# A change to a kernel

A Trainium2 kernel in raw Bass. Each change is traced through the code before it is run; then its result is given, and at the end why.

## The inputs

From the reference program:

~~~python
D_MODEL = 1024
BATCH = 1
SEQ = 1024
DEPTH = 2
DEC_BATCH = 1
DEC_SEQ = 512
PAST_LEN = 128
GRID_W = 64
Q_BLOCK = 128
EPS = 1e-6
ROPE_THETA = 10000.0
NEG_INF = -1e30
A_HEADS = 8
A_HEAD_DIM = 64
DILATED_CONFIGS = ((128, 1), (512, 4), (2048, 16))
MLA_HEADS = 8
MLA_Q_RANK = 256
MLA_KV_RANK = 128
MLA_NOPE_DIM = 64
MLA_ROPE_DIM = 32
MLA_V_DIM = 64
C_HEADS = 16
C_KV_HEADS = 4
C_HEAD_DIM = 64
A_WIDTH = A_HEADS * A_HEAD_DIM
B_WIDTH = MLA_HEADS * MLA_V_DIM
AB_WIDTH = A_WIDTH + B_WIDTH
SPLIT_AB = list(np.cumsum([A_WIDTH, A_WIDTH, A_WIDTH, MLA_Q_RANK, MLA_KV_RANK, MLA_ROPE_DIM]))
IN_AB = 3 * A_WIDTH + MLA_Q_RANK + MLA_KV_RANK + MLA_ROPE_DIM + AB_WIDTH
C_WIDTH = C_HEADS * C_HEAD_DIM
C_KV_WIDTH = C_KV_HEADS * C_HEAD_DIM
SPLIT_C = list(np.cumsum([C_WIDTH, C_KV_WIDTH, C_KV_WIDTH]))
IN_C = C_WIDTH + 2 * C_KV_WIDTH + C_WIDTH
N_EVEN_LAYERS = (DEPTH + 1) // 2
N_ODD_LAYERS = DEPTH // 2
kernel_name = "hybrid_dilated_mla_axial_gqa_encoder"
def setup_inputs(seed: int = 0) -> dict:
    key = jax.random.key(seed)
    ks = jax.random.split(key, 16)
    def w(k, shape, fan_in):
        return jax.random.normal(k, shape, jnp.float32) * (fan_in ** -0.5)
    def gain(k, shape):
        return 1.0 + 0.05 * jax.random.normal(k, shape, jnp.float32)
    return {
        "x_prompt": jax.random.normal(ks[0], (BATCH, SEQ, D_MODEL), jnp.float32),
        "x_sample": jax.random.normal(ks[1], (DEC_BATCH, DEC_SEQ, D_MODEL), jnp.float32),
        "norm_pre": gain(ks[2], (DEPTH, D_MODEL)),
        "norm_post": gain(ks[3], (DEPTH, D_MODEL)),
        "w_in_ab": w(ks[4], (N_EVEN_LAYERS, D_MODEL, IN_AB), D_MODEL),
        "mla_q_norm": gain(ks[5], (N_EVEN_LAYERS, MLA_Q_RANK)),
        "w_uq": w(ks[6], (N_EVEN_LAYERS, MLA_Q_RANK, MLA_HEADS * (MLA_NOPE_DIM + MLA_ROPE_DIM)), MLA_Q_RANK),
        "mla_kv_norm": gain(ks[7], (N_EVEN_LAYERS, MLA_KV_RANK)),
        "w_ukv": w(ks[8], (N_EVEN_LAYERS, MLA_KV_RANK, MLA_HEADS * (MLA_NOPE_DIM + MLA_V_DIM)), MLA_KV_RANK),
        "w_out_ab": w(ks[9], (N_EVEN_LAYERS, AB_WIDTH, D_MODEL), AB_WIDTH),
        "w_in_c": w(ks[10], (N_ODD_LAYERS, D_MODEL, IN_C), D_MODEL),
        "c_q_norm": gain(ks[11], (N_ODD_LAYERS, C_HEAD_DIM)),
        "c_k_norm": gain(ks[12], (N_ODD_LAYERS, C_HEAD_DIM)),
        "w_out_c": w(ks[13], (N_ODD_LAYERS, C_WIDTH, D_MODEL), C_WIDTH),
    }
def setup_inputs(seed=0):
    import zlib
    import numpy as np
    out = dict(_drawn_inputs(seed))
    spreads = {}
    factors = {'mla_q_norm': 3.33}
    for name, (base, spread) in spreads.items():
        noise = np.random.default_rng([zlib.crc32(name.encode()), seed]).standard_normal(out[name].shape)
        drawn = base * np.exp(spread * noise) if base else spread * noise
        out[name] = __import__('jax').numpy.asarray(drawn.astype(out[name].dtype))
    for name, factor in factors.items():
        out[name] = (out[name] * factor).astype(out[name].dtype)
    return out
~~~

## The kernel

This version passes the check below. Parts that the changes do not touch are left out, as marked.

~~~python
import itertools
from contextlib import ExitStack
from dataclasses import dataclass
from typing import Callable
import concourse.bass as bass
from concourse import mybir
F32 = mybir.dt.float32
F32R = mybir.dt.float32r
ALU = mybir.AluOpType
ACT = mybir.ActivationFunctionType
AX_X = mybir.AxisListType.X
P = 128
# ... lines 13 to 15 left out
T = SEQ + DEC
CH = 512
NC = T // CH
TT = T // P
# ... lines 20 to 72 left out
class Projection:
# ... lines 74 to 81 left out
    gates: int
# ... lines 83 to 85 left out
    gates_stored: Callable
def bank_of(n, first, count):
    return n % 6 if n < first else (3, 2, 0, 1, 4)[(count - 1 - n) % 5]
def entry(nc, ar, S, A, gpre, gpost, ones, epst, sc, base, acc, sums):
    tiles = [("latent", t) for t in range(3)] + [("rope key", 0)] + [("qA", t) for t in range(4)] + [
        ("kA", t) for t in range(4)]
    gates = [("gate", t) for t in range(KT)]
    W = [("x", t, 8, D) for t in range(12)] + [("values", u % 4, 2, D) for u in range(8)] + [
        ("uq", 0, 2, D), ("uq rope", 0, 2, 512), ("ukv", 0, 1, D)] + [("x", 12 + t, 8, D) for t in range(8)]
    V0, L0, G0 = 12, 20, 23
    U = [(tiles[t], t, c) for c in range(NC) for t in range(2)]
# ... lines 97 to 107 stand in the diff
    first_unit = {}
    for n, (_, w, _) in enumerate(U):
        first_unit.setdefault(w, n)
    for h in range(2):
        for q in range(4):
            first_unit[V0 + 4 * h + q] = first_unit[V0 + 4 * h + 3]
    last_unit = {w: max([n for n in range(N) if U[n][1] == w], default=0) for w in range(len(W))}
    for h in range(2):
        for q in range(3):
            last_unit[V0 + 4 * h + q] = first_unit[V0 + 4 * h] - 1
    begins = [[w for w in range(len(W)) if first_unit[w] == n] for n in range(N)]
# ... lines 119 to 124 stand in the diff
    for n in range(N):
        if kind[n] in ("qA", "kA", "value", "qB", "kB", "vB"):
            order.append(n)
        if n - LAG in ropes:
            order.append(n - LAG)
    place = {n: i for i, n in enumerate(order)}
    late = [n for n in order if kind[n] in ("qA", "kA") or n in ropes]
    WIDE = place[kind.index("qB")]
    def stage_of(i):
        return i % 4 if i < WIDE else (i - WIDE) % 6
    def uses(i):
        return sum(stage_of(j) == stage_of(i) for j in range(i))
    STAT = [(c, q) for c in range(NC) for q in range(2)]
    STAT0 = 14
    scale_b = float(HD + ROPE) ** -0.5
    x_in = [[ar.sem(f"e_x_in{c}_{k}") for k in range(0, KT, 2)] for c in range(NC)]
# ... lines 141 to 145 left out
    mm_done, acc_read = ar.sem("e_mm_done"), ar.sem("e_acc_read")
    l_sq, l_add, l_norm, l_hi, l_lo = (ar.sem(f"e_l_{n}") for n in ("sq", "add", "norm", "hi", "lo"))
    hi_done, lo_done = ar.sem("e_hi"), ar.sem("e_lo")
# ... lines 149 to 169 left out
    rtok = at("rtok", [P, TT], F32, SMALL)
# ... lines 171 to 173 left out
    def bank(n):
        return acc[bank_of(n, gate0, N)]
    def last_user(b, n=N):
        return max((m for m in range(n) if bank_of(m, gate0, N) == b), default=-1)
# ... lines 178 to 186 left out
    def gain_of(w):
# ... lines 188 to 190 left out
        return gpre[0][:, 2 * u:2 * u + 2] if name == "values" else g_lat[:, 0:2] if nk == 2 else g_lat[:, 2:3]
    def sync(sp, between):
        def load(w):
# ... lines 194 to 199 left out
            elif name == "values":
# ... lines 201 to 212 left out
        def store(n):
            name, j = U[n][0]
            c, i = U[n][2], place[n]
            if n in late:
                sp.wait_ge(lo_done, late.index(n) + 1)
            else:
                sp.wait_ge(acc_read, n + 1)
            for part, st in (("hi", sh), ("lo", sl)):
                src = st[stage_of(i)][rows(n), :]
                if name in ("value", "vB"):
                    dst = S["vA" if name == "value" else "vB", part][:, c, :]
                elif name in ("qA", "kA") and c < 2:
                    dst = sides(S[name, part][j * P:(j + 1) * P, 0:SEQ])[:, :, c * 256:c * 256 + 256]
                    src = sides(src)
                elif name == "rope key":
                    dst = S["krB", part][:, cols(c)]
                else:
                    dst = S[name, part][j * P:(j + 1) * P, cols(c)]
                sp.dma_start(dst, src).then_inc(stored[stage_of(i)], 16)
        def store_gate(g):
            n = gated_units[g]
            t, c = U[n][0][1], U[n][2]
            sp.wait_ge(g_mul, g + 1)
            sp.dma_start(S["gate0"][t * P:(t + 1) * P, cols(c)], ta[g % 3][:]).then_inc(g_stored[g % 3], 16)
# ... lines 237 to 247 left out
        for n in range(N):
# ... lines 249 to 251 left out
            for m in (n, n - LAG):
                if m >= 0 and m in place and (m in ropes) == (m != n):
                    store(m)
            if n - 2 in gated_units:
                store_gate(gated_units.index(n - 2))
            if n >= gate0:
                between(n - gate0)
        for g in range(NC * KT - 2, NC * KT):
            store_gate(g)
    def rest_free(sp):
        sp.wait_ge(mm_done, gate0)
        sp.wait_ge(r_sin, len(ropes))
# ... lines 264 to 268 left out
    def gpsimd(pool, between):
        def by_gain(x, w):
            return x[:, 0:W[w][3]].rearrange("p (k n) -> p k n", k=W[w][2])
        def scaled(w):
            g = gain_of(w)
            pool.wait_ge(raw_in[w % 2], 16 * (w // 2 + 1))
            if W[w][0] == "uq":
                pool.wait_ge(tab_in, 48)
            nc.gpsimd.tensor_tensor(by_gain(raw[w % 2], w), by_gain(raw[w % 2], w),
                                    g.unsqueeze(2).to_broadcast([P, W[w][2], W[w][3] // W[w][2]]), ALU.mult
                                    ).then_inc(w_mul, 1)
# ... lines 280 to 297 left out
        def rotate(n):
            i, r, c = ropes.index(n), rows(n), U[n][2]
# ... lines 300 to 303 left out
            nc.gpsimd.tensor_tensor(ta[s][r, :], ta[s][r, :], cos[r, pc], ALU.mult).then_inc(r_cos, 1)
            nc.gpsimd.tensor_tensor(tb[s][r, :], tb[s][r, :], sin[r, pc], ALU.mult).then_inc(r_sin, 1)
        def gated(g):
            pool.wait_ge(g_sig, g + 1)
            nc.gpsimd.tensor_tensor(ta[g % 3][:], ta[g % 3][:], tb[g % 3][:], ALU.mult).then_inc(g_mul, 1)
        pool.wait_ge(gain_in, 64)
        scaled(0)
        low_weights(0)
        low_x(0)
        scaled(1)
        low_weights(1)
# ... lines 315 to 324 stand in the diff
                rotate(n - 1)
            if n - 1 in gated_units:
                gated(gated_units.index(n - 1))
            if 0 <= n - STAT0 - 2 < 12 and (n - STAT0) % 2 == 0:
                low_latent((n - STAT0 - 2) // 2)
            if n >= gate0:
                between(n - gate0)
        gated(NC * KT - 1)
    def tensor(pe, between):
        def square_sum(i, x):
            wait_count(pe, deviation, i - 1)
# ... lines 336 to 341 left out
        def latent_square_sum(j):
# ... lines 343 to 349 left out
            square_sum(NC + j, sq[q][:])
        def token_scales():
            pe.wait_ge(rstd_ready, NC)
            pe.wait_ge(deviation, NC)
            for i in range(TT):
                mm = nc.tensor.matmul(sums[NC % 2][:, i:i + 1], rstd[0:1, token_tile(i)], ones[0:1, 0:1],
                                      start=True, stop=True)
            mm.then_inc(tok_ready, 1)
        def products(n):
            (name, j), w, c = U[n]
            b = w % 2
            out = bank(n)
            if name in ("latent", "rope key", "qA", "kA", "gate"):
                for k in range(KT):
                    if w == 0:
                        pe.wait_ge(x_lo_v if k % 2 == 0 else x_lo_p, c * (KT // 2) + k // 2 + 1)
                    ks = slice(k * P, (k + 1) * P)
# ... lines 367 to 372 stand in the diff
                    for i, (a, x) in enumerate(((wh, LH), (wh, LL), (wl, LH))):
                        mm = nc.tensor.matmul(out, a[b][:, o:o + P], x[:, k, cols(c)], start=(k + i == 0),
                                              stop=(k == 1 and i == 2))
            elif name == "kB":
                for i, (a, x) in enumerate(((wh, LH), (wh, LL), (wl, LH))):
                    mm = nc.tensor.matmul(out, a[b][:, j * P:(j + 1) * P], x[:, 2, cols(c)], start=(i == 0),
                                          stop=(i == 2))
            else:
                tok = slice(j * P, (j + 1) * P)
                for i, (x, a) in enumerate(((LH, wh), (LL, wh), (LH, wl))):
                    mm = nc.tensor.matmul(out, x[:, 2, tok], a[b][:, 512:1024], start=(i == 0), stop=(i == 2))
            mm.then_inc(mm_done, 1)
        def values(half, n0):
            for q in range(4):
                w = V0 + 4 * half + q
                b = w % 2
                pe.wait_ge(w_lo, w + 1)
                for i in range(6):
                    if q == 0:
                        wait_count(pe, acc_read, n0 + i - 5)
                    for kk in range(2):
                        k = 2 * q + kk
                        ws = slice(kk * CH, (kk + 1) * CH)
                        for j, (x, a) in enumerate(((XH, wh), (XL, wh), (XH, wl))):
                            mm = nc.tensor.matmul(bank(n0 + i), x[:, k, token_tile(6 * half + i)], a[b][:, ws],
                                                  start=(k + j == 0), stop=(k == KT - 1 and j == 2))
                    if q == 3:
                        mm.then_inc(mm_done, 1)
                if q < 3:
                    mm.then_inc(v_used, 1)
        for n in range(N):
            if kind[n] == "value":
                if U[n][2] % 6 == 0:
                    values(U[n][2] // 6, n)
            else:
                for w in begins[n]:
                    pe.wait_ge(w_lo, w + 1)
                if kind[n] == "qB" and kind[n - 1] != "qB":
                    pe.wait_ge(l_lo, 9)
                wait_count(pe, acc_read, last_user(bank_of(n, gate0, N), n) + 1)
                products(n)
            if n in (0, 2, 4):
                x_square_sum(n // 2)
            if n == 11:
                token_scales()
# ... lines 418 to 424 stand in the diff
            if w >= 2 and W[w - 2][0] == "values" and W[w - 2][1] < 3:
                act.wait_ge(v_used, (w - 2 - V0) // 4 * 3 + W[w - 2][1] + 1)
            elif w >= 2:
                act.wait_ge(mm_done, last_unit[w - 2] + 1)
            nc.scalar.activation(wh[w % 2][:, 0:W[w][3]], raw[w % 2][:, 0:W[w][3]], ACT.Copy).then_inc(w_hi, 1)
        def split_x(c):
            for k in range(KT):
                if k % 2 == 0:
                    act.wait_ge(x_in[c][k // 2], 16)
                nc.scalar.activation(XH[:, k, cols(c)], XF[:, k, cols(c)], ACT.Copy).then_inc(x_hi, 1)
                if k == 0:
# ... lines 436 to 446 left out
        def latent_root(j):
            c, q = STAT[j]
            wait_count(act, l_norm, 3 * c - 1 if q == 0 else 3 * c)
            root(NC + j, ssum[1 - q][:], (2 - q) * P)
        def latent_squares(j):
            c, q = STAT[j]
            if q == 0:
                act.wait_ge(x_sum, (KT - 1) * NC)
                act.wait_ge(total, NC + j)
# ... lines 456 to 467 left out
        def high(n):
# ... lines 469 to 473 left out
            if n in ropes:
                act.wait_ge(r_sum, ropes.index(n) + 1)
                nc.scalar.activation(out, ta[ropes.index(n) % 3][rows(n), :], ACT.Copy).then_inc(hi_done, 1)
# ... lines 477 to 479 left out
            else:
# ... lines 481 to 483 left out
                scale = rtok[:, U[n][2]:U[n][2] + 1] if kind[n] == "value" else scale_b if kind[n] == "qB" else 1.0
# ... lines 485 to 500 left out
        for n in range(N):
            for w in splits[n]:
                high_weights(w)
            for m in (n, n - LAG):
                if m >= 0 and m in place and (m in ropes) == (m != n):
# ... lines 506 to 508 left out
            if kind[n] == "gate":
                sigmoid(gated_units.index(n))
# ... lines 511 to 517 left out
            if n >= gate0:
                between(n - gate0)
    def vector(dve, between):
# ... lines 521 to 532 left out
        def evict(n):
            (name, j), w, c = U[n]
            if name in ("latent", "rope key", "qA", "kA", "gate"):
                dve.wait_ge(rstd_ready, c + 1)
            if name in ("value", "qB", "kB", "vB"):
# ... lines 538 to 549 left out
                                        ).then_inc(acc_read, 1)
            elif name in ("qA", "kA"):
                i = place[n]
                wait_count(dve, stored[stage_of(i)], 32 * uses(i))
                out, x, r = sl[stage_of(i)][:], bank(n), rstd[:, cols(c)]
                nc.vector.scalar_tensor_tensor(
                    out=sides(out), in0=from_sides(x), scalar=HD ** -0.5 if name == "qA" else 1.0,
                    in1=from_sides(r), op0=ALU.mult, op1=ALU.mult).then_inc(acc_read, 1)
            elif name == "gate":
                g = gated_units.index(n)
                wait_count(dve, g_stored[g % 3], 16 * (g // 3))
                nc.vector.tensor_tensor(ta[g % 3][:], bank(n), rstd[:, cols(c)], ALU.mult).then_inc(acc_read, 1)
            else:
                i, r = ropes.index(n), rows(n)
                s = i % 3
                if name == "rope key":
                    nc.vector.tensor_tensor(ta[s][r, :], bank(n)[r, :], rstd[r, cols(c)], ALU.mult
                                            ).then_inc(acc_read, 1)
                else:
                    nc.vector.tensor_scalar(ta[s][:], bank(n), scale_b, None, ALU.mult).then_inc(acc_read, 1)
                dve.wait_ge(acc_read, n + 1)
                nc.vector.stream_shuffle(tb[s][r, :], ta[s][r, :], SWAP16).then_inc(r_swap, 1)
        def rotated(n):
            i, r = ropes.index(n), rows(n)
            dve.wait_ge(r_cos, i + 1)
            dve.wait_ge(r_sin, i + 1)
            nc.vector.tensor_tensor(ta[i % 3][r, :], ta[i % 3][r, :], tb[i % 3][r, :], ALU.add).then_inc(r_sum, 1)
        def low(n):
            i, r = place[n], rows(n)
            out = sl[stage_of(i)][r, :]
            dve.wait_ge(hi_done, i + 1)
            if n in ropes:
                dve.wait_ge(r_sum, ropes.index(n) + 1)
                full = ta[ropes.index(n) % 3][r, :]
# ... lines 584 to 586 left out
            nc.vector.tensor_tensor(out.bitcast(F32R), full, sh[stage_of(i)][r, :], ALU.subtract
                                    ).then_inc(lo_done, 1)
        def normalise(j):
            c, q = STAT[j]
            dve.wait_ge(rstd_ready, NC + j + 1)
            for k in ((0, 1), (2,))[q]:
                nc.vector.tensor_tensor(LF[:, k, cols(c)], LF[:, k, cols(c)], ssum[1 - q][:], ALU.mult
                                        ).then_inc(l_norm, 1)
        nc.vector.memset(ones[:], 1.0).then_inc(ones_set, 1)
        nc.vector.memset(epst[:], EPS).then_inc(ones_set, 1)
        split_x(0)
# ... lines 598 to 603 stand in the diff
            if kind[n] in ("qA", "kA"):
                low(n)
            if n - LAG in ropes:
                low(n - LAG)
            if n == 12:
                dve.wait_ge(tok_ready, 1)
                nc.vector.tensor_copy(rtok[:], sums[NC % 2][:, 0:TT]).then_inc(tok_done, 1)
            j = (n - STAT0) // 2
            if 0 <= j < 6 and (n - STAT0) % 2 == 0:
                c, q = STAT[j]
                if q == 0:
                    dve.wait_ge(l_sq, 3 * c + 2)
                    nc.vector.tensor_tensor(sq[0][:], sq[0][:], sq[1][:], ALU.add).then_inc(l_add, 1)
# ... lines 617 to 623 stand in the diff
    V0 = 12
    tiles = [("gate", t) for t in range(2)] + [("qC", t) for t in range(8)] + [("kC", t) for t in range(2)]
    late_gates = [("gate", t) for t in range(2, KT)]
    W = [("x", 10 + t, 8, D) for t in range(2)] + [("x", t, 8, D) for t in range(10)] + [
        ("values", u, 2, 512) for u in range(4)] + [("x", 12 + t, 8, D) for t in range(6)]
    U = [(tiles[t], t, c) for c in range(NC) for t in range(2)]
    U += [(tiles[t], t, c) for t in range(2, 12) for c in range(NC)]
    U += [(("value", i), V0 + 3, i) for i in range(TT // 2)]
    U += [(late_gates[t], V0 + 4 + t, c) for t in range(6) for c in range(NC)]
    N = len(U)
    kind = [u[0][0] for u in U]
    qk = [n for n in range(N) if kind[n] in ("qC", "kC")]
    gates = [n for n in range(N) if kind[n] == "gate"]
    staged = [n for n in range(N) if kind[n] != "gate"]
    v0 = kind.index("value")
    gate0 = N - 3 * len(late_gates)
    first_unit, last_unit = {}, {}
    for n, (_, w, _) in enumerate(U):
        first_unit.setdefault(w, n)
        last_unit[w] = n
    for q in range(3):
        first_unit[V0 + q], last_unit[V0 + q] = v0, v0 - 1
    first_unit[V0 + 3] = v0
    begins = [[w for w in range(len(W)) if first_unit[w] == n] for n in range(N)]
    splits = [[w for w in range(2, len(W)) if max(first_unit[w - 1], last_unit[w - 2] + 1) == n] for n in range(N)]
    def stage_of(n):
        return staged.index(n) % 4
    def stored_before(i):
        return 32 * len(range(i % 4, i, 4))
    x_in = [[ar.sem(f"n_x_in{c}_{k}") for k in range(0, KT, 2)] for c in range(NC)]
# ... lines 654 to 661 left out
    hi_done, lo_done = ar.sem("n_hi"), ar.sem("n_lo")
# ... lines 663 to 684 left out
    rtok = at("rtok", [P, TT], F32, SMALL)
# ... lines 686 to 688 left out
    def bank(n):
        return acc[bank_of(n, gate0, N)]
    def last_user(b, n=N):
        return max((m for m in range(n) if bank_of(m, gate0, N) == b), default=-1)
# ... lines 693 to 697 left out
    def sync(sp, between):
# ... lines 699 to 709 left out
        def store(n):
            (name, j), _, c = U[n]
            if name == "value":
                sp.wait_ge(acc_read, n + 1)
            else:
                sp.wait_ge(lo_done, qk.index(n) + 1)
            for part, st in (("hi", sh), ("lo", sl)):
                src = st[stage_of(n)][:]
                if name != "value":
                    sp.dma_start(S[name, part][j * P:(j + 1) * P, cols(c)], src).then_inc(stored[stage_of(n)], 16)
                    continue
                sp.dma_start(S["vC", part][:, 2 * j:2 * j + 2, :], src.rearrange("p (i d) -> p i d", i=2)
                             ).then_inc(stored[stage_of(n)], 16)
        def store_gate(g):
            (_, t), _, c = U[gates[g]]
# ... lines 725 to 735 left out
        for n in range(N):
# ... lines 737 to 743 left out
            if n - 1 in gates:
                store_gate(gates.index(n - 1))
            if n >= gate0:
                between(n - gate0)
        store_gate(len(gates) - 1)
    def rest_free(sp):
        sp.wait_ge(mm_done, gate0)
# ... lines 751 to 756 left out
    def gpsimd(pool, between):
        def by_gain(x, w):
            return x[:, 0:W[w][3]].rearrange("p (k n) -> p k n", k=W[w][2])
        def scaled(w):
            g = gain_of(w)
            pool.wait_ge(raw_in[w % 2], 16 * (w // 2 + 1))
            nc.gpsimd.tensor_tensor(by_gain(raw[w % 2], w), by_gain(raw[w % 2], w),
                                    g.unsqueeze(2).to_broadcast([P, W[w][2], W[w][3] // W[w][2]]), ALU.mult
                                    ).then_inc(w_mul, 1)
# ... lines 766 to 777 left out
        def rotate(n):
            (name, _), _, c = U[n]
            i, b = qk.index(n), 0 if name == "qC" else 2
# ... lines 781 to 789 left out
        scaled(0)
        low_weights(0)
        low_x(0)
        scaled(1)
# ... lines 794 to 796 left out
        for n in range(N):
            for w in splits[n]:
                scaled(w)
# ... lines 800 to 802 left out
            if n in gates:
                gated(gates.index(n))
            if n >= gate0:
                between(n - gate0)
    def tensor(pe, between):
# ... lines 808 to 813 left out
        def head_sums(n):
            i = qk.index(n)
            if i == 0:
                pe.wait_ge(tab_in, 96)
            if i < 2:
                pe.wait_ge(deviation, NC)
# ... lines 820 to 822 left out
        def token_scales():
            pe.wait_ge(rstd_ready, NC)
            pe.wait_ge(acc_read, v0 - 1)
            for i in range(TT):
                mm = nc.tensor.matmul(bank(v0 + 4)[:, i:i + 1], rstd[0:1, token_tile(i)], ones[0:1, 0:1],
                                      start=True, stop=True)
            mm.then_inc(tok_ready, 1)
        def products(n):
            (name, j), w, c = U[n]
            b = w % 2
            out = bank(n)
            for k in range(KT):
                if w == 0:
                    pe.wait_ge(x_lo_v if k % 2 == 0 else x_lo_p, c * (KT // 2) + k // 2 + 1)
                ks = slice(k * P, (k + 1) * P)
# ... lines 838 to 843 stand in the diff
                w = V0 + q
                b = w % 2
                pe.wait_ge(w_lo, w + 1)
                if q == 1:
                    head_sums(v0 - 1)
                for i in range(TT):
                    if q == 0 and i % 2 == 0:
                        pe.wait_ge(acc_read, n0 + i // 2 - 5)
                    if q == 0 and i == 8:
                        pe.wait_ge(tok_done, 1)
                    out = bank(n0 + i // 2)[:, i % 2 * 256:i % 2 * 256 + 256]
                    for kk in range(2):
                        k = 2 * q + kk
                        ws = slice(kk * 256, (kk + 1) * 256)
                        for j, (x, a) in enumerate(((XH, wh), (XL, wh), (XH, wl))):
                            mm = nc.tensor.matmul(out, x[:, k, token_tile(i)], a[b][:, ws],
                                                  start=(k + j == 0 and i % 2 == 0),
                                                  stop=(k == KT - 1 and j == 2), skip_group_check=True)
                    if q == 3 and i % 2 == 1:
                        mm.then_inc(mm_done, 1)
                if q < 3:
                    mm.then_inc(v_used, 1)
        for n in range(N):
            if kind[n] == "value":
                if n == v0:
                    values(n)
            else:
                for w in begins[n]:
                    pe.wait_ge(w_lo, w + 1)
                wait_count(pe, acc_read, last_user(bank_of(n, gate0, N), n) + 1)
                products(n)
            if n in (0, 2, 4):
                x_square_sum(n // 2)
            if n - 1 in qk and n != v0:
                head_sums(n - 1)
# ... lines 879 to 885 stand in the diff
            if w >= 2 and W[w - 2][0] == "values" and W[w - 2][1] < 3:
                act.wait_ge(v_used, W[w - 2][1] + 1)
            elif w >= 2:
                act.wait_ge(mm_done, last_unit[w - 2] + 1)
            nc.scalar.activation(wh[w % 2][:, 0:W[w][3]], raw[w % 2][:, 0:W[w][3]], ACT.Copy).then_inc(w_hi, 1)
        def split_x(c):
            for k in range(KT):
                if k % 2 == 0:
                    act.wait_ge(x_in[c][k // 2], 16)
                nc.scalar.activation(XH[:, k, cols(c)], XF[:, k, cols(c)], ACT.Copy).then_inc(x_hi, 1)
                if k == 0:
# ... lines 897 to 907 left out
        def square(n):
            i = qk.index(n)
# ... lines 910 to 912 left out
        def head_scale(n):
            i = qk.index(n)
# ... lines 915 to 920 left out
        def high(n):
            wait_count(act, stored[stage_of(n)], stored_before(staged.index(n)))
            out = sh[stage_of(n)][:].bitcast(F32R)
            if n in qk:
                act.wait_ge(r_norm, qk.index(n) + 1)
                nc.scalar.activation(out, ta[qk.index(n) % 3][:], ACT.Copy).then_inc(hi_done, 1)
# ... lines 927 to 933 left out
        def sigmoid(g):
            act.wait_ge(acc_read, gates[g] + 1)
# ... lines 936 to 947 left out
        for n in range(N):
# ... lines 949 to 957 left out
            if n in gates:
                sigmoid(gates.index(n))
            if n == 2:
                root(2)
            if n >= gate0:
                between(n - gate0)
    def vector(dve, between):
# ... lines 965 to 981 left out
        def evict(n):
            c = U[n][2]
# ... lines 984 to 995 left out
            if n in gates:
                g = gates.index(n)
                if 6 <= g < 9:
                    dve.wait_ge(lo_done, len(qk))
# ... lines 1000 to 1002 left out
            s = qk.index(n) % 3
            if qk.index(n) < 3:
                dve.wait_ge(g_stored[s], 32)
            wait_count(dve, lo_done, qk.index(n) - 2)
# ... lines 1007 to 1009 left out
        def finish(n):
            i = qk.index(n)
# ... lines 1012 to 1018 left out
            nc.vector.tensor_tensor(ta[s][:], ta[s][:], tsd[i % 2][:], ALU.mult).then_inc(r_norm, 1)
        def low(n):
            i = qk.index(n)
            dve.wait_ge(r_norm, i + 1)
            dve.wait_ge(hi_done, i + 1)
            nc.vector.tensor_tensor(sl[stage_of(n)][:].bitcast(F32R), ta[i % 3][:], sh[stage_of(n)][:], ALU.subtract
                                    ).then_inc(lo_done, 1)
        split_x(0)
        split_x(1)
        split_x(2)
        for n in range(N):
            if n == v0:
# ... lines 1031 to 1036 stand in the diff
            if n - 2 in qk and n < v0:
                low(n - 2)
            if n in (4, 8):
                prepare(n // 2 - 2)
            if n == v0 - 1:
# ... lines 1042 to 1048 stand in the diff
    NH, NS = len(heads), 10
    G = NH * NS
    NP, NQ = SEQ // P, DEC // P
    LAG = 3
    SLOW_HI, SLOW_LO = (3, 5), (4, 8)
    NA = sum(x[0] == "a" for x in heads)
    stacked = [x[0] != "b" for x in heads]
    KQ = [HD if s else HD + ROPE for s in stacked]
    shared = heads[0][0] == "c"
    key_of = [h // 4 if shared else h for h in range(NH)]
    n_units = [24 if h < NA else 20 for h in range(NH)]
    n_sample = [8 if h < NA else 4 for h in range(NH)]
    unit0 = [sum(n_units[:h]) for h in range(NH + 1)]
# ... lines 1062 to 1122 left out
    with ar.scope() as sc:
# ... lines 1124 to 1145 left out
        VH = [at(f"VH{i}", [P, TT, 2 * HD], F32R, o) for i, o in enumerate((val0, val1))]
        VL = [at(f"VL{i}", [P, TT, HD], F32R, o + 6144) for i, o in enumerate((val0, val1))]
        PF = [at(f"PF{i}", [P, 2 * CH], F32, SPLIT_HI + 4096 * i) for i in range(4)]
        PH = [at(f"PH{i}", [P, 2 * CH], F32R, SPLIT_HI + 16384 + 4096 * i) for i in range(4)]
        PL = [at(f"PL{i}", [P, 2 * CH], F32R, SPLIT_HI + 32768 + 4096 * i) for i in range(4)]
# ... lines 1151 to 1169 left out
        late = [o + 4096 * i for o in (key0, rest1) for i in range(3)]
        w_at = [(half0 + 16384, half0 + 20480), (half1 + 16384, half1 + 20480)]
        w_at += [early[2 * i:2 * i + 2] for i in range(EARLY - 2)] + [late[2 * i:2 * i + 2] for i in range(KT - EARLY)]
# ... lines 1173 to 1176 left out
        R = [at(f"res{i}", [P, CH], F32, early[8] + 2048 * i) for i in range(2)]
        sq = [at(f"sq{i}", [P, CH], F32, late[4] + 2048 * i) for i in range(2)]
        sq_sum, rstd = (at(n, [P, CH], F32, late[5] + 2048 * i) for i, n in enumerate(("sq_sum", "rstd")))
        if NA:
            sizes = (512, 4 * BW, 4 * BW, 32, 4 * BLOW, 4096, 4 * BW, 4 * BW, 4 * BLOW, 4 * BLOW)
            place = list(itertools.accumulate(sizes, initial=half1))
            BD, BL_ = (at(n, [P, BW], F32, place[1 + i]) for i, n in enumerate(("BD", "BL")))
            slope = at("slope", [P, 8], F32, place[3])
            BF = at("BF", [P, BLOW], F32, place[4])
            BS = at("BS", [P, 2 * CH], F32, place[5])
            Bhi = [at(f"Bhi{i}", [P, BW], F32R, (place[6], place[7], half0)[i]) for i in range(3)]
# ... lines 1188 to 1194 stand in the diff
        def y_of(j, t):
            return Y[j][t // 2][:, t % 2, :]
        def own_bias(t, m, n):
            return t[:, 384 - P * m:384 - P * m + n]
        def cross_bias(t, side, m, v0, v1):
            o = BOWN + (1 - side) * BCROSS + 32 - P * m
            return t[:, o + v0:o + v1]
        block = sc.enter_context(nc.Block())
        n_const = 5 if NA else 2
        n_set = 4
        def keys(h):
# ... lines 1206 to 1216 left out
        def stages():
            for period in range(NC + 1):
                g, a, p = (j if 0 <= j < NC else None for j in (period + 1, period, period - 1))
# ... lines 1220 to 1223 left out
        def _(sp):
# ... lines 1225 to 1228 left out
            def rows(name, part, i, n):
                return S[name, part][i * n:(i + 1) * n, :]
            def load_max(h):
# ... lines 1232 to 1234 left out
                if kind == "b":
                    sp.dma_start(q[HD:96, :].bitcast(F32), rows("qrB", "hi", i, ROPE)).then_inc(in_q[h % 3], 16)
                    sp.dma_start(KA[k % 3][0:HD, :].bitcast(F32), rows("kB", "hi", i, HD)).then_inc(in_k[k % 3], 16)
                    sp.dma_start(KA[k % 3][HD:96, :].bitcast(F32), S["krB", "hi"]).then_inc(in_k[k % 3], 16)
                else:
                    sp.dma_start(q[HD:P, :].bitcast(F32), rows("q" + kind.upper(), "hi", i, HD)
                                 ).then_inc(in_q[h % 3], 16)
                    if new_key[h]:
                        ki, name = (i // 4, "kC") if kind == "c" else (i, "kA")
                        for o, part in ((0, "hi"), (HD, "lo")):
                            sp.dma_start(KA[k % 3][o:o + HD, :].bitcast(F32), rows(name, part, ki, HD)
                                         ).then_inc(in_k[k % 3], 16)
            def load_rest(h):
# ... lines 1248 to 1250 left out
                if kind == "b":
                    sp.dma_start(q[0:HD, :].bitcast(F32), rows("qB", "lo", i, HD)).then_inc(in_q3[h % 2], 16)
                    sp.dma_start(q[HD:96, :].bitcast(F32), rows("qrB", "lo", i, ROPE)).then_inc(in_q3[h % 2], 16)
                    sp.dma_start(k[0:HD, :].bitcast(F32), rows("kB", "lo", i, HD)).then_inc(in_k3[b], 16)
# ... lines 1255 to 1264 left out
            def load_values(h):
# ... lines 1266 to 1268 left out
                for t, part in ((VH, "hi"), (VL, "lo")):
                    sp.dma_start(t[b][:, :, 0:HD].bitcast(F32),
                                 S["v" + kind.upper(), part][:, :, vi * HD:(vi + 1) * HD]).then_inc(in_v[b], 16)
# ... lines 1272 to 1289 left out
            def between(g):
                if g == 1:
                    first.rest_free(sp)
                    load_constants()
                    load_max(0)
                    load_rest(0)
                    load_values(0)
                if g == first.gates - 2:
                    sp.wait_ge(first.mm_done, first.units - 3)
                    load_max(1)
            first.sync(sp, between)
# ... lines 1301 to 1357 left out
            for t, g, a, p in stages():
                if g is not None and g * KT + t + NG < NC * KT:
# ... lines 1360 to 1362 left out
                if p is not None and t >= 2:
                    m = p * KT + t - 2
                    wait_count(sp, y_ready, m)
                    if m + 1 < NC * KT:
# ... lines 1367 to 1369 left out
            sp.wait_ge(y_ready, NC * KT)
            store(NC * KT - 2)
            sp.wait_ge(y_out, 16 * NC * KT // 2)
# ... lines 1373 to 1382 left out
        def _(pe):
# ... lines 1384 to 1470 left out
            def pv(g, between=()):
# ... lines 1472 to 1503 left out
                on, n_hi = hi_at[g]
                pe.wait_ge(p_hi[on], n_hi)
                for pc, kt, out, st, en in halves():
                    for i, (w, r) in enumerate(((vh, P), (vl, HD))):
                        nc.tensor.matmul(out[0:r], w[:, kt, :], PH[p][:, pc], start=(st and i == 0), stop=False,
                                         skip_group_check=h < NA)
                for u in between:
                    max_unit(h + 1 if s + LAG < NS else h + 2, u)
                on, n_lo = lo_at[g]
                pe.wait_ge(p_lo[on], n_lo)
                for pc, kt, out, st, en in halves():
# ... lines 1515 to 1527 stand in the diff
                h, s = g // NS, g % NS
                units = units_of(h + 1, s) if h + 1 < NH else ()
                some = len(units) // 2
                scores(h, s)
                if g >= LAG:
                    pv(g - LAG, units[:some])
                else:
                    for u in units[:some]:
                        max_unit(h + 1, u)
                if s == 3 and h + 1 < NH:
                    transpose_max(h + 1, 0)
# ... lines 1539 to 1578 left out
        def _(act):
# ... lines 1580 to 1601 left out
            def between(g):
                if g == MAX0 - 1:
                    act.wait_ge(const_in, 16 * n_const)
                    nc.scalar.activation(ident[:], ident_in[:], ACT.Copy).then_inc(const_set, 1)
            first.scalar(act, between)
# ... lines 1607 to 1649 left out
        def _(dve):
# ... lines 1651 to 1662 left out
            def maximum(h, u):
                x = u % 2
                dve.wait_ge(m_ready, unit0[h] + u + 1)
                if h < NA:
                    side, m, sample, cross, v0, v1 = pair_max_of(u)
                    i, n = side * (2 if sample else 4) + m, v1 - v0
                    table = cross_bias(Bhi[h % 3], side, m, v0, v1) if cross else own_bias(Bhi[h % 3], m, n)
                    if u == 0:
                        dve.wait_ge(b_hi, h + 1)
                    nc.vector.tensor_tensor_reduce(
                        out=BS[:, x * CH:x * CH + n], in0=SM[:, x * CH:x * CH + n], in1=table.bitcast(F32),
                        scale=1.0, scalar=-3.0e38, op0=ALU.add, op1=ALU.max,
                        accum_out=(MS if sample else MH)[:, i, cross:cross + 1]).then_inc(m_done, 1)
                    return
                src = SM[:, x * CH:(x + 1) * CH]
                q0, k0 = max_of(u)
                qi = (q0 % SEQ) // P
                dst = M[:, AUG + qi:AUG + qi + 1] if u < NQ else MH[:, qi, x:x + 1]
                nc.vector.reduce_max(dst, src, axis=AX_X).then_inc(m_done, 1)
# ... lines 1682 to 1705 left out
            def gate(n):
                j, t = n // KT, n % KT
                if n in (0, 6, 7, 8, 12, 16):
                    dve.wait_ge(x_in[(0, 6, 7, 8, 12, 16).index(n)], 16)
# ... lines 1710 to 1714 left out
                nc.vector.tensor_tensor(XL[j][:, t, :], XF[j][:, t, :], xh(j, t).bitcast(F32), ALU.subtract
                                        ).then_inc(x_lo, 1)
            def normalise(h, prompt):
                b, n = h % 2, 2 * h + prompt + 1
                dve.wait_ge(z_inv, n)
                wait_count(dve, (st_prompt if prompt else st_sample)[b], 16 * (h // 2))
                if h == 0 and not prompt:
                    first.gates_stored(dve)
                c = slice(0, SEQ) if prompt else slice(SEQ, T)
                out, x, r = OB[b][:, c], (OP if prompt else OS)[0:HD, :], RZ[:, c]
                if h < NA:
# ... lines 1726 to 1732 stand in the diff
                    nc.vector.memset(M[:].bitcast(F32), 0.0).then_inc(const_set, 1)
                    dve.wait_ge(const_set, n_set)
                    if NA:
# ... lines 1736 to 1742 stand in the diff
                if g == prompt_at - 1:
                    both(0)
                if g in (sample_at, prompt_at):
                    augment(0, g == prompt_at)
            first.vector(dve, between)
            set_ones(1, late_set)
            for g in range(G):
                h, s = g // NS, g % NS
                units = units_of(h + 1, s) if h + 1 < NH else ()
# ... lines 1752 to 1757 stand in the diff
                    low(g - 1)
                if s in SLOW_HI:
                    dve.wait_ge(e_done, g + 1)
# ... lines 1761 to 1768 stand in the diff
                    bias(h + 2)
                if s == 4 and h + 1 < NA:
                    bias_full(h + 1)
                for u in units[some:]:
                    maximum(h + 1, u)
                if s == 2 and h + 1 < NA:
                    both_sample(h + 1)
                if s == NS - 1 and h + 1 < NH:
                    both(h + 1)
                n = gated_before(h, s, 2)
                if n is not None:
# ... lines 1780 to 1784 left out
            normalise(NH - 1, 1)
# ... lines 1786 to 1808 left out
        def _(pool):
# ... lines 1810 to 1818 left out
            def between(g):
                if g == MAX0 and NA:
                    bias_low(0)
            first.gpsimd(pool, between)
# ... lines 1823 to 1836 left out
def build_trunk(nc, A):
# ... lines 1838 to 1840 left out
    S = {"O": scratch("att_out", [32 * HD, T]),
         "X1": scratch("x_mid", [D, T]),
         "gate0": scratch("silu_gate0", [D, T]), "gate1": scratch("silu_gate1", [D, T])}
    for part in ("hi", "lo"):
        for name, shape in (("qA", [512, T]), ("kA", [512, T]), ("vA", [P, TT, 512]),
                            ("qB", [512, T]), ("qrB", [256, T]), ("kB", [512, T]), ("krB", [ROPE, T]), ("vB", [P, TT, 512]),
                            ("qC", [1024, T]), ("kC", [256, T]), ("vC", [P, TT, 256])):
            S[name, part] = scratch(f"{name}_{part}", shape)
# ... lines 1849 to 1862 left out
def shape_constants():
# ... lines 1864 to 1885 left out
    c["bias_count"] = np.where(held > 0, np.log(np.maximum(held, 1).astype(np.float64)), 0.0).astype(np.float32)
# ... lines 1887 to 1929 left out
~~~

## The check

Each version is built for the chip and then run in the instruction-level simulator with its race detector on. The run must end, and the outputs must be finite and agree with the reference within bounds. A version can fail by a data race, a semaphore race, a deadlock, NaN or inf, wrong values, a read of memory that it has not written, or a refusal by the build. The simulator fills memory that was never written with NaN and refuses most reads of bytes that still belong to an earlier tile.

## Change 1, to the kernel above

~~~diff
--- before.py
+++ after.py
@@ -97,11 +97,11 @@
     U += [(tiles[t], t, c) for t in range(2, 12) for c in range(NC)]
     U += [(("value", i), V0 + 4 * (i // 6) + 3, i) for i in range(TT)]
     U += [(("qB", j), L0, c) for c in range(NC) for j in range(4)]
+    U += [(("qrB", j), L0 + 1, c) for c in range(NC) for j in range(2)]
+    kv = [(("kB", j), L0 + 2, c) for c in range(NC) for j in range(4)] + [(("vB", i), L0 + 2, i) for i in range(TT)]
+    U += kv[0:8]
     for c in range(NC):
-        for j in range(2):
-            U += [(("qrB", j), L0 + 1, c), (("kB", 2 * j), L0 + 2, c), (("kB", 2 * j + 1), L0 + 2, c)]
-    for c in range(NC):
-        U += [(gates[0], G0, c)] + [(("vB", i), L0 + 2, i) for i in range(6 * c, 6 * c + 6) if c < 2]
+        U += [(gates[0], G0, c)] + kv[8 * c + 8:8 * c + 16]
     U += [(gates[t], G0 + t, c) for t in range(1, KT) for c in range(NC)]
     N = len(U)
     kind = [u[0][0] for u in U]
@@ -119,6 +119,7 @@
     splits = [[w for w in range(2, len(W)) if max(first_unit[w - 1], last_unit[w - 2] + 1) == n] for n in range(N)]
     ropes = [n for n in range(N) if kind[n] in ("rope key", "qrB")]
     gated_units = [n for n in range(N) if kind[n] == "gate"]
+    scaled_early = {first_unit[L0 + 1] + 4: G0, first_unit[G0]: G0 + 1}
     gate0 = gated_units[NC]
     LAG = 4
     order = []
@@ -315,10 +316,10 @@
         low_x(1)
         low_x(2)
         for n in range(N):
-            if n == first_unit[G0]:
-                scaled(G0 + 1)
+            if n in scaled_early:
+                scaled(scaled_early[n])
             for w in splits[n]:
-                if w != G0 + 1:
+                if w not in scaled_early.values():
                     scaled(w)
                 low_weights(w)
             if n - 1 in ropes:
@@ -367,6 +368,8 @@
                     for i, (a, x) in enumerate(((wh, XH), (wh, XL), (wl, XH))):
                         mm = nc.tensor.matmul(out, a[b][:, ks], x[:, k, cols(c)], start=(k + i == 0),
                                               stop=(k == KT - 1 and i == 2))
+                    if n >= gate0 and k in (2, 5):
+                        between(n - gate0, k // 3)
             elif name in ("qB", "qrB"):
                 for k in range(2):
                     o = k * (W[w][3] // 2) + j * P
@@ -418,7 +421,7 @@
             if 0 <= n - STAT0 - 1 < 12 and (n - STAT0) % 2 == 1:
                 latent_square_sum((n - STAT0 - 1) // 2)
             if n >= gate0:
-                between(n - gate0)
+                between(n - gate0, 2)
     def scalar(act, between):
         def high_weights(w):
             act.wait_ge(w_mul, w + 1)
@@ -598,6 +601,8 @@
         split_x(1)
         split_x(2)
         for n in range(N):
+            if n >= gate0:
+                between(n - gate0, 0)
             evict(n)
             if n - (LAG - 1) in ropes:
                 rotated(n - (LAG - 1))
@@ -617,7 +622,7 @@
             if 0 <= j - 1 < 6 and (n - STAT0) % 2 == 0:
                 normalise(j - 1)
             if n >= gate0:
-                between(n - gate0)
+                between(n - gate0, 1)
     return Projection(sync, gpsimd, tensor, scalar, vector, mm_done, acc_read, N, N - gate0, (len(W) - 1) % 2,
                       last_user, rest_free, gates_stored)
 def inner(nc, ar, S, A, gain, ones, epst, sc, base, acc, sums):
@@ -838,6 +843,8 @@
                 for i, (a, x) in enumerate(((wh, XH), (wh, XL), (wl, XH))):
                     mm = nc.tensor.matmul(out, a[b][:, ks], x[:, k, cols(c)], start=(k + i == 0),
                                           stop=(k == KT - 1 and i == 2))
+                if n >= gate0 and k in (2, 5):
+                    between(n - gate0, k // 3)
             mm.then_inc(mm_done, 1)
         def values(n0):
             for q in range(4):
@@ -879,7 +886,7 @@
             if n == v0 - 1:
                 token_scales()
             if n >= gate0:
-                between(n - gate0)
+                between(n - gate0, 2)
     def scalar(act, between):
         def high_weights(w):
             act.wait_ge(w_mul, w + 1)
@@ -1031,6 +1038,8 @@
                 finish(n - 1)
                 low(n - 2)
                 low(n - 1)
+            if n >= gate0:
+                between(n - gate0, 0)
             evict(n)
             if n - 1 in qk and n != v0:
                 finish(n - 1)
@@ -1042,7 +1051,7 @@
                 dve.wait_ge(tok_ready, 1)
                 nc.vector.tensor_copy(rtok[:], bank(v0 + 4)[:, 0:TT]).then_inc(tok_done, 1)
             if n >= gate0:
-                between(n - gate0)
+                between(n - gate0, 1)
     return Projection(sync, gpsimd, tensor, scalar, vector, mm_done, acc_read, N, N - gate0, (len(W) - 1) % 2,
                       last_user, rest_free, gates_stored)
 def layer(nc, ar, l, tag, A, S, heads, gpost, ones, epst, xin, xout, project):
@@ -1188,7 +1197,7 @@
             Blo = [at(f"Blo{i}", [P, BLOW], F32R, place[8 + i]) for i in range(2)]
         MAX0 = 7
         def units_beside(g):
-            return range(3 * (g - MAX0), min(3 * (g - MAX0 + 1), n_units[0])) if g >= MAX0 else ()
+            return range(3 * (g - MAX0), min(3 * (g - MAX0 + 1), n_units[0])) if g >= MAX0 else range(0)
         sample_at, prompt_at = MAX0 + (n_sample[0] - 1) // 3 + 1, MAX0 + (n_units[0] - 1) // 3 + 1
         def xh(j, t):
             return XH[j][t][:]
@@ -1515,13 +1524,13 @@
                     mm = nc.tensor.matmul(out, vh[:, kt, :], PL[p][:, pc], start=False,
                                           stop=(en or h < NA), skip_group_check=h < NA)
                 mm.then_inc(pv_done, 1)
-            def between(g):
-                if g == MAX0:
+            def between(g, part):
+                if g == MAX0 and part == 0:
                     pe.wait_ge(const_in, 16 * n_const)
                     pe.wait_ge(const_set, n_set)
-                for u in units_beside(g):
+                for u in units_beside(g)[part:part + 1]:
                     max_unit(0, u)
-                if g in (sample_at, prompt_at):
+                if g in (sample_at, prompt_at) and part == 2:
                     transpose_max(0, g == prompt_at)
             first.tensor(pe, between)
             for g in range(G):
@@ -1726,7 +1735,11 @@
                     out = out.rearrange("p (v s) -> p s v", s=2)
                     x, r = (y.rearrange("p (s v) -> p s v", s=2) for y in (x, r))
                 nc.vector.tensor_tensor(out, x, r, ALU.mult).then_inc(o_prompt if prompt else o_sample, 1)
-            def between(g):
+            def between(g, part):
+                if part == 0:
+                    for u in units_beside(g)[0:2]:
+                        maximum(0, u)
+                    return
                 if g == MAX0 - 1:
                     dve.wait_ge(const_in, 16 * n_const)
                     set_ones(0, const_set)
@@ -1736,7 +1749,7 @@
                         bias(0)
                         bias_full(0)
                         bias(1)
-                for u in units_beside(g):
+                for u in units_beside(g)[2:]:
                     maximum(0, u)
                 if g == sample_at - 1 and NA:
                     both_sample(0)
@@ -1752,6 +1765,8 @@
                 some = len(units) // 2
                 if s == 1 and h > 0:
                     augment(h, 1)
+                if s == 4 and h > 0:
+                    normalise(h - 1, 1)
                 if s == 4 and h + 1 < NH:
                     augment(h + 1, 0)
                 if g > 0 and (g - 1) % NS in SLOW_LO:
@@ -1761,8 +1776,6 @@
                     nc.vector.tensor_copy(used(PH[g % 4], h, s), used(PF[g % 4], h, s)).then_inc(p_hi[1], 1)
                 for u in units[:some]:
                     maximum(h + 1, u)
-                if s == 4 and h > 0:
-                    normalise(h - 1, 1)
                 if s == 6:
                     normalise(h, 0)
                 if s == 5 and h + 2 < NA:
~~~

### Trace

1. Diff in order.
 - `U` of `entry` is reordered: six `qrB` units in a row, then `kv[0:8]`, then gate 0 with `kv[8:16]`, `kv[16:24]` and `kv[24:32]`. This touches `ropes`, `place`, stages, banks, and the `ta`/`tb` rings.
 - `scaled_early` moves `scaled(G0)` and `scaled(G0 + 1)` on GpSimd (`raw`, `w_mul`).
 - The TensorE `between` is called with part 0, 1 or 2, twice from inside `products`, in both projections.
 - The VectorE `between` is called before `evict` (part 0) and after (part 1).
 - `units_beside` returns `range(0)` instead of `()`.
 - The PE and DVE `between` bodies split their units.
 - `normalise(h - 1, 1)` moves earlier within s == 4.

2. Unit numbers of `entry`. There are 6 + 30 = 36 projection units, and values are 36..47. `qB` is 48..59 and `qrB` is 60..65. `kv[0:8]` is 66..73. Gate 74 is followed by 75..82, gate 83 by 84..91, and gate 92 by nothing, since `kv` has 12 + 12 = 24 entries. The remaining 21 gates are 93..113. N is 114 and gate0 is 93, so no unit is lost or repeated. `kB` still precedes `vB`, and all of them use weight slot L0 + 2 = 22.

3. Weight splits. `first_unit` is 60, 66, 74 and 93 for w = 21, 22... with w = 20 at 48: that is, 21 at 60, 22 at 66, 23 at 74, 24 at 93. `last_unit` of 20, 21, 22, 23 is 59, 65, 91, 92. Splits: w = 22 at max(60, 60) = 60; w = 23 at max(66, 66) = 66; w = 24 at max(74, 92) = 92; w = 25 at 93. `scaled_early` is {64: 23, 74: 24}. GpSimd scales 22 at n = 60, 23 at 64, 24 at 74 and 25 at 93, in ascending order, so the cumulative `w_mul` keeps its meaning for `act.wait_ge(w_mul, w + 1)`. Can the early `scaled(23)` wait for a load that SP cannot issue? The load loop of SP is left out. The raw buffer it needs was released by weight 21, split at n = 48, so nothing printed makes a cycle.

4. Order and stages. `order` takes a rope unit at n + LAG. At n = 64 comes 60, at 65 comes 61, then 66, 62, 67, 63, 68, 64, 69, 65. SP's `for m in (n, n - LAG)` walks in the same order, so hi/lo counts and the six-stage ring stay consistent. The stage ring is indexed by place and closes.

5. The other ring is `ta[i % 3]`, `tb[i % 3]` with `i = ropes.index(n)`. `ropes` holds the rope key units first: tile index 3 gives units 9, 10, 11, thus indices 0, 1, 2. Units 60..65 then have indices 3..8, slots 0, 1, 2, 0, 1, 2. Unit 60 and unit 63 both use slot 0, only three units apart. In the old order `qrB` stood at 60, 63, 66, 69, so slot 0 was reused at 69, well after everything of unit 60 was over.

6. How long does slot 0 live for unit 60?
 - DVE n = 60: `evict(60)` writes `ta[0]` by `tensor_scalar`, then `stream_shuffle(tb[s]...)` writes `tb[0]` and increments `r_swap`.
 - Pool n = 61: `rotate(60)` multiplies `ta[0]` by cos (`r_cos`) and `tb[0]` by sin (`r_sin`), both in place.
 - DVE n = 63: `rotated(60)`, since n - (LAG - 1) = 60, adds `tb[0]` into `ta[0]` (`r_sum`).
 - ACT n = 64: `high(60)` reads `ta[0]`.
 - DVE n = 64: `low(60)` reads `ta[0]`.
 The slot is therefore needed up to DVE trip 64.

7. DVE trip 63 by hand: `evict(n)` comes first in the loop, then `if n - (LAG - 1) in ropes: rotated(n - (LAG - 1))`. So `evict(63)` writes fresh `ta[0]` and `tb[0]` before `rotated(60)` has added the old pair. The add then sums unit 63's values, perhaps partly rotated, and `high(60)`/`low(60)` split those. Units 61 and 62 suffer likewise from 64 and 65.

8. Does anything order `evict(63)` behind Pool's `rotate(60)`? The rope branch prints `i, r = ropes.index(n), rows(n)`, `s = i % 3`, then the `tensor_scalar` with no ring wait. The DVE waits on `r_cos`/`r_sin` for index 3 are in `rotated(60)`, which stands after the write. Earlier trips 61 and 62 ask `rotated(58)` and `rotated(59)`, which are not ropes. Through PE: product 63 needs weight 21 and the release of bank 63 % 6 = 3, whose last user is 57; neither follows from Pool's rotation of 60. Through ACT: `high(60)` comes only at n = 64. So DVE's write of `ta[0]` and Pool's in-place write of `ta[0]` have no edge between them. Engines run in parallel and are ordered only through semaphores, as the Trainium skill's Architecture page says. Pool at n = 60 also spends time on `scaled(22)` and `low_weights(22)`, which widens the gap.

9. Lines 538 to 549 of `evict` are left out and might hold a wait reached by ropes. A wait there on unit 60's `r_cos`/`r_sin` would still leave step 7's overwrite; one on its `lo_done` would block DVE on its own later increment. No unseen wait in `evict` makes the printed order right. The printed rope branch shows none.

10. Hooks. In PE, part 0 and part 1 run inside `products` after k = 2 and 5, part 2 after the unit. `units_beside(g)[part:part + 1]` gives one unit each, all three covered. DVE takes the first two before `evict` and `[2:]` after, in ascending u, matching `m_ready`. The PE unit of g finishes with no need of that unit's own eviction, since late banks (3, 2, 0, 1, 4) repeat after five units. At g = 7 PE waits `const_set`, set by DVE's part 1 and ScalarE's `between` at g = 6: closed by `if g == MAX0 - 1`. `range(0)[0:2]` is empty and legal, where `()[...]` would have been too. An interleaved max product need not disturb the open gate group; `SM`'s own placement is left out.

11. `normalise(h - 1, 1)` now precedes `augment(h + 1, 0)`, `low(g - 1)` and the slow high copy in its trip. Its `z_inv` producer is in left-out lines. Its count 2(h - 1) + 2 concerns the previous head; no printed cycle arises.

12. Weighing. The weight schedule, place order and hook split hold in the printed lines. The three-deep rope ring does not hold six consecutive rope units at a lag of three to four. First met is the unordered write of `ta[0]` by `evict(63)` against Pool's cos product of unit 60, with `tb[0]` the same. Wrong query rope values follow behind it, and a hang only if an unseen ring wait exists. The forecast is a data race.

Verdict before the run: it fails with a data race (chance of passing: 4 in 100).

### Result

The version failed with a data race.

~~~text
RaceCondition: Single-core race (core 0)
WRITE(e_ta0_59) without proper synchronization with prior op WRITE(e_ta0_59) which is Pool instruction #79, but this WRITE is only synchronized with Pool instructions through #76.
Prior Instruction I-11276 :  PL TensorTensor wait:S[e_r_swap]>=4 out=[dt.float32@e_ta0_59_set:[[512, 128], [1, 512]]] in=[dt.float32@e_ta0_59_set:[[512, 128], [1, 512]], dt.float32@e_cos_68_set:[[1024, 128], [1, 512]]] op=AluOpType.mult  update:S[e_r_cos]++1
Current Instruction I-9509 : DVE TensorScalarPtr wait:S[e_mm_done]>=64 out=[dt.float32@e_ta0_59_set:[[512, 128], [1, 512]]] in=[dt.float32@ab_OP_set+512:[[1024, 128], [1, 512]], 0.10206207261596575] op0=AluOpType.mult reverse0=False op1=AluOpType.bypass reverse1=False apply_transpose=False is_tensor_scalar_addr=False is_scalar_tensor_tensor=False is_tensor_tensor_scan=False negate_second_output=False  update:S[e_acc_read]++1
~~~

## Trying a fix

Steps 5 to 8 found this fault: Pool #79 is the cos product of unit 60, and the DVE write waiting for `e_mm_done` 64 is `evict(63)`. A repair must finish `low(60)` first; `LAG = 2` orders it so, and a `lo_done` wait guards slot reuse.

~~~diff
--- before.py
+++ after.py
@@ -122,5 +122,5 @@
     scaled_early = {first_unit[L0 + 1] + 4: G0, first_unit[G0]: G0 + 1}
     gate0 = gated_units[NC]
-    LAG = 4
+    LAG = 2
     order = []
     for n in range(N):
@@ -566,4 +566,6 @@
                 i, r = ropes.index(n), rows(n)
                 s = i % 3
+                if i >= 3:
+                    dve.wait_ge(lo_done, late.index(ropes[i - 3]) + 1)
                 if name == "rope key":
                     nc.vector.tensor_tensor(ta[s][r, :], bank(n)[r, :], rstd[r, cols(c)], ALU.mult
~~~

Trip 62 now runs `rotated(61)` and `low(60)`, so the new wait before `evict(63)` is already answerable. That `lo_done` count covers Pool's products, the sum and ACT's high copy. `order`, `late`, stores and copies all follow `LAG`. The risk is a left-out load or table wait that relied on the longer lag, or a hidden fault in the new hooks or the moved `normalise`. A pass is more likely than not. Chance of passing: 71 in 100.

The patched version passed the check.

The pass confirms that shortening `LAG` to 2 together with the `lo_done` wait closes the fault; the patched version was not run on a chip. It is a cure: `low(n)` now precedes `evict(n + 3)`. The price is slack: `rotated` follows its unit by one trip instead of three. The unit order, early scaling and hooks stay. Neither hunk was tested alone, and the wait with `LAG = 4` would hang DVE by the code. The "must" of the try is too strong: a ring with more slots would also keep unit 63 off the slot of unit 60.

## Why change 1 failed

The rule is that of the Trainium skill's Architecture page: engines run in parallel and synchronize only through semaphores. Before the change the spacing of the `qrB` units protected the ring. DVE reached the `r_cos` and `r_sin` waits of `rotated(60)`, and then `low(60)` in trip 64, before it wrote slot 0 again at 69. A chip is harmed: even with Pool on time, `rotated(60)` would add unit 63's values.

The trace in hindsight. The forecast was right, with the pair that step 12 named. Steps 5 to 8 decided it.

Two steps are false in part. Step 1 says that `scaled_early` moves `scaled(G0)` and `scaled(G0 + 1)`; the old code already called `scaled(G0 + 1)` at `first_unit[G0]`, so only `scaled(G0)` leaves its split. Step 11 says `normalise(h - 1, 1)` now precedes "`low(g - 1)` and the slow high copy in its trip". At s == 4, `SLOW_HI` is (3, 5) and (g - 1) % NS is 3, which is not in `SLOW_LO` (4, 8), so neither runs. It moves ahead of `augment(h + 1, 0)` and `maximum` over `units[:some]`. The verdict is untouched.

Step 9 faced left-out lines of `evict`; the failure shows that none of them ordered this pair. Steps 3, 10 and 11 left the load loop, the placement of `SM` and the `z_inv` producer open. The failure did not settle them, but the patched version keeps those parts of the change and passed the check.

To carry over. When a reorder brings units that share a small buffer ring closer together, compare the reuse distance with the trip of the slot's last reader, and check that the wait on the other engine's work stands before the overwrite in the queue.
